# A change to a kernel

A Trainium2 kernel in raw Bass. Each change is traced through the code before it is run; then its result is given, and at the end why.

## The inputs

From the reference program:

~~~python
D_MODEL = 1024
BATCH = 1
SEQ = 512
DEPTH = 2
HEAD_DIM = 64
A_HEADS = 4
A_PATTERNS = ((128, 1), (512, 4), (2048, 16))
B_HEADS = 4
B_Q_RANK = 384
B_KV_RANK = 256
B_NOPE = 64
B_ROPE = 32
B_V = 64
C_Q_HEADS = 8
C_KV_HEADS = 2
GRID_W = 64
ROPE_THETA = 10000.0
REL_BUCKETS = 32
REL_MAX_DIST = 1024
D_FF = 4 * D_MODEL
Q_BLOCK = 128
EPS = 1e-6
NEG_BIG = -1e30
ALPHA = (2 * DEPTH) ** 0.25
BETA = (8 * DEPTH) ** -0.25
ADA_INIT = 0.1
A_W = A_HEADS * HEAD_DIM
IN_SIZES = (A_W, A_W, A_W,
            B_Q_RANK, B_KV_RANK, B_ROPE,
            C_Q_HEADS * HEAD_DIM, C_KV_HEADS * HEAD_DIM, C_KV_HEADS * HEAD_DIM)
IN_COLS = sum(IN_SIZES)
IN_SPLITS = tuple(int(v) for v in np.cumsum(IN_SIZES)[:-1])
MIX_OUT = A_W + B_HEADS * B_V + C_Q_HEADS * HEAD_DIM
kernel_name = 'hybrid_dilated_mla_axialgqa_encoder'
_drawn_inputs = setup_inputs
def setup_inputs(seed: int = 0) -> dict:
    key = jax.random.key(seed)
    ks = jax.random.split(key, 20)
    f32 = jnp.float32
    nrm = lambda k, shape, s: jax.random.normal(k, shape, f32) * s
    gain = lambda k, shape: 1.0 + 0.01 * jax.random.normal(k, shape, f32)
    return {
        'x': nrm(ks[0], (BATCH, SEQ, D_MODEL), 1.0),
        'c': nrm(ks[1], (BATCH, D_MODEL), 1.0),
        'w_ada': nrm(ks[2], (DEPTH, D_MODEL, 6 * D_MODEL), ADA_INIT * D_MODEL ** -0.5),
        'b_ada': nrm(ks[3], (DEPTH, 6 * D_MODEL), 0.01),
        'w_in': nrm(ks[4], (DEPTH, D_MODEL, IN_COLS), D_MODEL ** -0.5),
        'mla_q_norm': gain(ks[5], (DEPTH, B_Q_RANK)),
        'mla_w_uq': nrm(ks[6], (DEPTH, B_Q_RANK, B_HEADS * (B_NOPE + B_ROPE)), B_Q_RANK ** -0.5),
        'mla_kv_norm': gain(ks[7], (DEPTH, B_KV_RANK)),
        'mla_w_ukv': nrm(ks[8], (DEPTH, B_KV_RANK, B_HEADS * (B_NOPE + B_V)), B_KV_RANK ** -0.5),
        'gqa_q_norm': gain(ks[9], (DEPTH, HEAD_DIM)),
        'gqa_k_norm': gain(ks[10], (DEPTH, HEAD_DIM)),
        'rel_bias': nrm(ks[11], (REL_BUCKETS, A_HEADS), 0.5),
        'w_o': nrm(ks[12], (DEPTH, MIX_OUT, D_MODEL), BETA * MIX_OUT ** -0.5),
        'ln1_g': gain(ks[13], (DEPTH, D_MODEL)),
        'ln1_b': nrm(ks[14], (DEPTH, D_MODEL), 0.01),
        'w1': nrm(ks[15], (DEPTH, D_MODEL, D_FF), D_MODEL ** -0.5),
        'w2': nrm(ks[16], (DEPTH, D_FF, D_MODEL), BETA * D_FF ** -0.5),
        'ln2_g': gain(ks[17], (DEPTH, D_MODEL)),
        'ln2_b': nrm(ks[18], (DEPTH, D_MODEL), 0.01),
    }
def setup_inputs(seed=0):
    import zlib
    import numpy as np
    out = dict(_drawn_inputs(seed))
    spreads = {}
    factors = {'b_ada': 4.586,
     'mla_q_norm': 8.0,
     'mla_w_uq': 2.759,
     'mla_kv_norm': 8.0,
     'gqa_q_norm': 8.0,
     'gqa_k_norm': 8.0,
     'rel_bias': 3.589,
     'ln1_g': 3.778,
     'ln1_b': 3.781,
     'ln2_g': 3.9,
     'ln2_b': 3.82}
    for name, (base, spread) in spreads.items():
        noise = np.random.default_rng([zlib.crc32(name.encode()), seed]).standard_normal(out[name].shape)
        drawn = base * np.exp(spread * noise) if base else spread * noise
        out[name] = __import__('jax').numpy.asarray(drawn.astype(out[name].dtype))
    for name, factor in factors.items():
        out[name] = (out[name] * factor).astype(out[name].dtype)
    return out
~~~

## The kernel

This version passes the check below. Parts that the changes do not touch are left out, as marked.

~~~python
import concourse.bass as bass
from concourse import mybir
from contextlib import ExitStack
import numpy as np
D = 1024
S = 512
DEPTH = 2
P = 128
KT = D // P
TT = S // P
HD = 64
FF = 4 * D
# ... lines 13 to 35 left out
JOBS = [("lnp", 8, 0), ("lnq", 8, 0), ("cqa", 4, 0), ("cqkv", 4, 0), ("bcq", 4, 0), ("bckv", 4, 0),
        ("av", 4, 0), ("tc", 2, 2), ("tk", 1, 3), ("aqk", 4, 0), ("tkv", 1, 2), ("uq", 2, 2),
        ("uk", 2, 0), ("bv", 4, 0), ("adm", 2, 0), ("ad0", 2, 0),
        ("wo0", 0, 4), ("wo1", 0, 4), ("lnr", 8, 0), ("lns", 8, 0), ("w1", 4, 0)]
FIRST_LAYER_ONLY = ("ad0", "adm")
JOB = {name: i for i, (name, _, _) in enumerate(JOBS)}
CHAIN = [name for name, _, _ in JOBS if name not in FIRST_LAYER_ONLY]
EVICTS = {"bckv": "AAAA", "av": "AAAA", "tc": "AADD", "tk": "ADDD", "aqk": "AAAA", "tkv": "DDA", "uq": "AADD"}
READY = {"lnp": 8, "lnq": 8, "tc": 4, "tk": 4, "tkv": 3, "uq": 4, "uk": 2, "bv": 4, "lnr": 8, "lns": 8}
# ... lines 45 to 48 left out
B_LAYER = sum(READY.values())
HEADS = [("C", h) for h in range(8)] + [("A", h) for h in range(4)] + [("B", h) for h in range(4)]
NH = len(HEADS)
KV = [i // 4 if i < 8 else i - 6 for i in range(NH)]
NKV = KV[-1] + 1
UNITS = NH * TT
T_LAG, LO_LAG, PV_LAG = 3, 4, 6
# ... lines 56 to 64 left out
def a_at(l, name):
    return l * A_FIRST + sum(a for n, a, _ in JOBS[:JOB[name]] if l == 0 or n not in FIRST_LAYER_ONLY)
def relus_at(l, gm):
    mods = min(gm, 2) * WIDE + max(gm - 2, 0) if l == 0 else min(gm, 1) * WIDE
    return a_at(l, "w1") + 4 + 4 * gm + mods
def d_before(name):
    return sum(d for _, _, d in JOBS[:JOB[name]])
def ready_before(name):
    return sum(READY.get(n, 0) for n, _, _ in JOBS[:JOB[name]])
def trunk(nc, t_in, out, scratch):
    F32, F32R = mybir.dt.float32, mybir.dt.float32r
    ALU, ACT, AX = mybir.AluOpType, mybir.ActivationFunctionType, mybir.AxisListType
    with ExitStack() as ctx:
        usable = nc.sbuf_usable_end - nc.sbuf_base - 1024
        ctx.enter_context(nc.sbuf_tensor("arena", [P, usable // 4], F32))
# ... lines 80 to 133 left out
        vB = over("vB", [P, TT, 256], 38912)
# ... lines 135 to 146 left out
        krope = over("krope", [P, TT, ROPE], 92160)
        cst = over("cst", [P, TT, 640], 18432)
        rt1 = over("rt1", [P, 640], 28672)
        rt2 = over("rt2", [P, 640], 31232)
        rsq = over("rsq", [P, TT, 640], 45056)
        sq_cq = over("sq_cq", [P, TT, RQ], 55296)
        sq_ckv = over("sq_ckv", [P, TT, RKV], 61440)
        cqT_hi = over("cqT_hi", [P, 3, S], 45056, F32R)
        cqT_lo = over("cqT_lo", [P, 3, S], 51200, F32R)
        ckvT_hi = over("ckvT_hi", [P, 2, S], 57344, F32R)
        ckvT_lo = over("ckvT_lo", [P, 2, S], 61440, F32R)
        u_hi = over("u_hi", [P, 5, 512], 65536, F32R)
        u_raw = over("u_raw", [P, 5, 512], 75776)
        u_lo = over("u_lo", [P, 5, 512], 75776, F32R)
        cq = over("cq", [P, TT, RQ], 86016)
        lnrow = over("lnrow", [P, 2, D], 34816)
        lnx_g = nc.alloc_sbuf_tensor_at("lnx_g", [P, D], F32, offset=hT_at + 4 * 2 * S)
        lnx_b = nc.alloc_sbuf_tensor_at("lnx_b", [P, D], F32, offset=hT_at + 4 * KT * S + 4 * 2 * S)
        lnxrow = over("lnxrow", [P, 2, D], 0)
        h2_hi = over("h2_hi", [P, 2, 4, S], 0, F32R)
        h2_lo = over("h2_lo", [P, 2, 4, S], 16384, F32R)
        acc = over("acc", [P, TT, D], 43008)
        relu = over("relu", [P, 2, S], 59392)
        sqr = over("sqr", [P, 2, S], 63488)
        relb = over("relb", [32, 4, P], 0)
        rel = over("rel", [32, 4], 2048)
        onehot = over("onehot", [32, 1024], 4096)
        lncnt = over("lncnt", [P, 1024], 8192)
        frow = over("frow", [P, 4, 1024], 12288)
        bank = [ctx.enter_context(nc.psum_tensor(f"bank{i}", [P, 512], F32)) for i in range(8)]
# ... lines 177 to 187 stand in the diff
            return (ODD, EVEN, ODD) if u == 0 else (EVEN, ODD, EVEN)
        def ln_bank(job, k):
            return banks(JOB[job])[k // 2][:, 256 * (k % 2):256 * (k % 2) + 256]
        def pair_tmp(k):
            return tmp[:, (k % 4) // 2, 256 * (k % 2):256 * (k % 2) + 256]
        def pair_cols(p):
            return slice(256 * p, 256 * p + 256)
        def t_bank(u):
            return bank[(3, 4, 7)[u % 3]]
        def sem(name):
            return ctx.enter_context(nc.semaphore(name))
        c_in, rel_in, table_in, const_in, x_in, small_in, up_in, ln_in, lnx_in, ropec_in = map(
            sem, ("c_in", "rel_in", "table_in", "const_in", "x_in", "small_in", "up_in", "ln_in", "lnx_in",
                  "ropec_in"))
        slab_in = [sem(f"slab_in{i}") for i in range(RING)]
        ada_in = [sem(f"ada_in{i}") for i in range(2)]
        band_in = [sem(f"band_in{i}") for i in range(2)]
        band_out, stored = sem("band_out"), sem("stored")
        setup_pool, setup_dve, setup_act, setup_pe = map(sem, ("setup_pool", "setup_dve", "setup_act", "setup_pe"))
        slab_hi_done, slab_lo_done, slab_free = sem("slab_hi_done"), sem("slab_lo_done"), sem("slab_free")
        up_hi_done, up_lo_done = sem("up_hi_done"), sem("up_lo_done")
        ada_half, mod_ready = sem("ada_half"), sem("mod_ready")
        bank_ready, evac_act, evac_dve = sem("bank_ready"), sem("evac_act"), sem("evac_dve")
        aff_ready = sem("aff_ready")
        xhat_ready, xhat_high = sem("xhat_ready"), sem("xhat_high")
        x_ready = sem("x_ready")
        ht_ready = sem("ht_ready")
        csq_done, cms_done, crstd_done, c_roped = map(sem, ("csq_done", "cms_done", "crstd_done", "c_roped"))
        bms_done, brstd_done, kr_roped = sem("bms_done"), sem("brstd_done"), sem("kr_roped")
        wo_tile, ff_tile = sem("wo_tile"), sem("ff_tile")
# ... lines 218 to 236 left out
        def new_kv(i):
            return i == 0 or KV[i] != KV[i - 1]
# ... lines 239 to 255 left out
        def _(sp):
            sp.dma_start(c_col[:, 0, :], t_in["c_col"]).then_inc(c_in, 16)
            sp.dma_start(rel[:, :], t_in["rel_bias"]).then_inc(rel_in, 16)
            def ada_load(lay, col, half):
                src = t_in["w_ada"][lay, 512 * half:512 * half + 512, col].rearrange("(k p) n -> p k n", p=P)
                sp.dma_start(ada_w[:, half, :, :], src).then_inc(ada_in[half], 16)
                if half == 0:
                    sp.dma_start(ada_b[0:1, :], t_in["b_ada"][lay, :, col]).then_inc(ada_in[0], 16)
            sp.wait_ge(setup_pool, 1)
            for n in range(2 * AHEAD):
                if n >= 2:
                    sp.wait_ge(ada_half, n - 1)
                ada_load(0, slice(512 * (n // 2), 512 * (n // 2) + 512), n % 2)
                if n == 1:
                    sp.dma_start(onehot[:, :], t_in["onehot"]).then_inc(table_in, 16)
                    sp.dma_start(lncnt[:, :], t_in["lncnt"].broadcast_to([P, 1024])).then_inc(table_in, 16)
                if n == 3:
                    sp.dma_start(X[:, :, :], t_in["x"].rearrange("(t p) d -> p t d", p=P)).then_inc(x_in, 16)
                if n == 2 * AHEAD - 1:
                    sp.dma_start(ropeT[:, :, :], t_in["ropeT"]).then_inc(const_in, 16)
                    sp.dma_start(ropeK[:, :, :, :], t_in["ropeK"]).then_inc(const_in, 16)
            def slab(dst_slot, src, at):
                wait_apart(sp, slab_free, at)
                sp.dma_start(slab_raw[:, dst_slot, 0:src.shape[-1]], src).then_inc(slab_in[dst_slot], 16)
            for l in range(DEPTH):
                for i in range(PRE):
                    name, col, width = CHUNKS[i // 8]
                    k = i % 8
                    if name == "w_o":
                        k = WO_ORDER[k]
                    slab(i % RING, t_in[name][l, k * P:(k + 1) * P, col:col + width], l * SLABS + i + 1)
                    if i == 7:
                        wait_apart(sp, aff_ready, l * 2 + 1)
                        sp.dma_start(colpack[:, :], t_in["colpack"][l]).then_inc(small_in, 16)
# ... lines 290 to 298 stand in the diff
                            sp.wait_ge(ada_half, 2 * AHEAD + n - 1)
                            col = 512 * ADA_COLS[n // 2]
                            ada_load(0, slice(col, col + 512), n % 2)
                    if l == 0 and i != 55:
                        ada_loads()
                    if i == 55:
                        wait_apart(sp, slab_free, l * SLABS + RING + 8 * (A_QK + 1))
                        if l > 0:
                            sp.dma_start(lnx_g[:, :], t_in["ln_rows"][l, 0:1, :].broadcast_to([P, D])
                                         ).then_inc(lnx_in, 16)
                            sp.dma_start(lnx_b[:, :], t_in["ln_rows"][l, 1:2, :].broadcast_to([P, D])
                                         ).then_inc(lnx_in, 16)
                        sp.wait_ge(ada_half, 2 * (LAST_AT if l else AHEAD + 4))
                        for h in range(4):
                            if h >= 2:
                                wait_apart(sp, maxed, l * UNITS + 4 * (7 + h))
                            src = bass.AP(tensor=scratch.tensor, offset=scratch.offset + h * P * 1024 + 127,
                                          ap=[[1023, P], [1, 896]])
                            sp.dma_start(bands[h % 2][:, :], src).then_inc(band_in[h % 2], 16)
                        if l == 0:
                            sp.wait_ge(maxed, 48)
                            ada_loads()
                        if l > 0:
                            wait_apart(sp, head_ready, l * NH + 13)
                            for j in range(2):
                                sp.dma_start(lnxrow[:, j, :], t_in["ln_rows"][l, j:j + 1, :].broadcast_to([P, D])
                                             ).then_inc(lnx_in, 16)
                wait_apart(sp, y_ready, l * NH + NH)
                sp.dma_start(lnrow[:, 0, :], t_in["ln_rows"][l, 2:3, :].broadcast_to([P, D])).then_inc(ln_in, 16)
                sp.dma_start(lnrow[:, 1, :], t_in["ln_rows"][l, 3:4, :].broadcast_to([P, D])).then_inc(ln_in, 16)
                def w1_slabs(g, at, slot):
                    for k in range(8):
                        slab(slot + k, t_in["w1"][l, k * P:(k + 1) * P, bass.ds(g * 512, 512)], at + k)
                def w2_slabs(g, at, slots):
                    for slot in slots:
                        slab(slot, t_in["w2"][l, bass.ds(g * 512 + slot % 4 * P, P),
# ... lines 335 to 367 left out
            sp.dma_start(lnrow[:, 0, :], t_in["ln_last"][0:1, :].broadcast_to([P, D])).then_inc(ln_in, 16)
            sp.dma_start(lnrow[:, 1, :], t_in["ln_last"][1:2, :].broadcast_to([P, D])).then_inc(ln_in, 16)
# ... lines 370 to 382 left out
        def _(pool):
# ... lines 384 to 398 left out
            for l in range(DEPTH):
# ... lines 400 to 438 left out
                for u in range(UNITS):
# ... lines 440 to 446 left out
                    if l > 0 and u == AFFINE_FROM:
                        pool.wait_ge(bank_ready, l * B_LAYER + 16)
# ... lines 449 to 453 left out
                wait_apart(pool, bank_ready, l * B_LAYER + B_LAYER)
# ... lines 455 to 489 left out
        def _(act):
            act.wait_ge(c_in, 16)
            act.activation(c_col[:, 1, :], c_col[:, 0, :], ACT.Exp, scale=-1.0).then_inc(setup_act, 1)
            for b in range(AHEAD):
                act.wait_ge(mod_ready, b + 1)
                act.activation(mods[:, 4 * b:4 * b + 4], bank[b][:, 0:4], ACT.Copy,
# ... lines 496 to 501 left out
            for l in range(DEPTH):
# ... lines 503 to 507 left out
                def evac(dst, src, **kw):
                    act.activation(dst, src, ACT.Copy, **kw).then_inc(evac_act, 1)
                def ln_evac(job, which, k, l=l):
                    p = int(job in ("lnq", "lns"))
                    act.wait_ge(bank_ready, l * B_LAYER + ready_before(job) + k // 2 * 2 + 2)
# ... lines 513 to 519 left out
                    act.activation(pair_tmp(k), ln_bank(job, k), ACT.Identity, **move).then_inc(evac_act, 1)
# ... lines 521 to 551 left out
                def gates_evac():
                    for b in range(2):
                        act.wait_ge(mod_ready, AHEAD + 4 + b + 1)
                        evac(gate[:, 0, 512 * b:512 * b + 512], banks(JOB["ad0"])[b][:, :], bias=1.0)
                def mods_evac():
                    act.wait_ge(mod_ready, AHEAD + 4)
                    src = banks(JOB["adm"])[0]
                    evac(mods[:, 16:24], src[:, 0:8])
                    evac(mods[:, 24:32], src[:, 8:16], bias=1.0)
                if l == 0:
                    norm_entry("lnp", 0, 0, 384)
                for k in range(8):
                    ln_evac("lnq", 0, k)
                for i in range(8, 16):
                    split(i, 384)
                for k in range(6):
                    split(16 + k, 384)
                    if k == 1:
                        act.wait_ge(band_out, 16)
                        slab_job_done(C_QA)
                        for t in range(TT):
                            evac(cst[:, t, 0:384], banks(JOB["cqa"])[t][:, 0:384])
                act.wait_ge(up_in, l * 32 + 32)
                for j in range(5):
                    act.activation(u_hi[:, j, :], u_raw[:, j, :], ACT.Copy).then_inc(up_hi_done, 1)
                slab_job_done(C_QKV)
                for t in range(TT):
                    src = banks(JOB["cqkv"])[t]
                    act.activation(cst[:, t, 384:640], src[:, 0:256], ACT.Copy)
                    evac(vC[:, t, :], src[:, 256:384])
                act.wait_ge(evac_act, a_at(l, "bcq"))
# ... lines 583 to 589 left out
                for t in range(TT):
                    evac(cq[:, t, :], banks(JOB["bcq"])[t][:, 0:RQ])
                act.wait_ge(evac_act, a_at(l, "bckv"))
# ... lines 593 to 604 left out
                for t in range(TT):
                    src = banks(JOB["bckv"])[t]
                    act.activation(ckv[:, t, :], src[:, 0:RKV], ACT.Copy)
                    evac(krope[:, t, :], src[:, RKV:RKV + ROPE])
                act.wait_ge(evac_act, a_at(l, "av"))
# ... lines 610 to 621 left out
                for t in range(TT):
                    evac(vA[:, t, :], banks(JOB["av"])[t][:, 0:256])
                for b in range(2):
                    act.wait_ge(bank_ready, l * B_LAYER + ready_before("tc") + 2 + b + 1)
                    evac(qC[:, b, :], banks(JOB["tc"])[b][:, :])
                    split(42 + b, 512)
                act.wait_ge(bank_ready, l * B_LAYER + ready_before("tk") + 1)
                evac(kC[:, :], banks(JOB["tk"])[0][:, :])
                split(44, 512)
                for b in range(3):
                    act.wait_ge(bank_ready, l * B_LAYER + ready_before("tk") + b + 2)
                    act.activation(cqT_hi[:, b, :], banks(JOB["tk"])[1 + b][:, :], ACT.Copy,
# ... lines 634 to 639 left out
                for b in range(4):
                    evac(qkA[:, b, :], banks(JOB["aqk"])[b][:, :], scale=SC_A if b < 2 else 1.0)
                for b in range(2):
                    act.wait_ge(bank_ready, l * B_LAYER + ready_before("tkv") + b + 1)
                    act.activation(ckvT_hi[:, b, :], banks(JOB["tkv"])[b][:, :], ACT.Copy,
                                   scale=colpack[:, 35 + b:36 + b]).then_inc(bT_hi_done, 1)
                act.wait_ge(bank_ready, l * B_LAYER + ready_before("tkv") + 3)
                for h in range(4):
                    ins = act.activation(kB[64:96, h, :], banks(JOB["tkv"])[2][0:32, :], ACT.Copy)
                ins.then_inc(evac_act, 1)
                for k in range(6, 8):
                    split(48 + k, 512)
                for b in range(2):
                    act.wait_ge(bank_ready, l * B_LAYER + ready_before("uq") + b + 1)
                    src = banks(JOB["uq"])[b]
                    act.activation(qB[0:64, 2 * b, :], src[0:64, :], ACT.Copy, scale=SC_B)
                    evac(qB[0:64, 2 * b + 1, :], src[64:128, :], scale=SC_B)
                def v_src(i):
                    m, h = HEADS[i]
                    if m == "C":
                        return vC[:, :, 64 * (h // 4):64 * (h // 4) + 64]
                    return (vA if m == "A" else vB)[:, :, 64 * h:64 * h + 64]
                def prepare_k(i):
                    ks, ksrc, for_hi, _ = head_k(i)
                    for at, to in for_hi:
                        ins = act.activation(k_hi[to, ks, :], ksrc[at, :], ACT.Copy)
                    ins.then_inc(k_hi_done, 1)
                def prepare_q(i):
                    s, qs, at, _ = head_q(i)
                    act.activation(q_hi[at, s, :], qs[at, :], ACT.Copy).then_inc(head_hi, 1)
                act.wait_ge(bank_ready, l * B_LAYER + ready_before("uq") + 4)
                act.wait_ge(evac_act, a_at(l, "uk"))
                prepare_k(0)
                prepare_q(0)
                for b in range(2):
                    act.wait_ge(bank_ready, l * B_LAYER + ready_before("uk") + b + 1)
# ... lines 676 to 685 stand in the diff
                        m, _ = HEADS[s // TT]
                        act.wait_ge(maxed, l * UNITS + s + 1)
                        if s >= 4:
                            act.wait_ge(transposed, l * UNITS + s - 3)
                        src = prob[:, s % 4, :] if m == "A" else bank[s % 3][:, :]
# ... lines 691 to 696 stand in the diff
                    if 0 <= u < UNITS:
                        act.wait_ge(transposed, l * UNITS + u + 1)
                        half = u // 2
                        if half >= 2 and u % 2 == 0:
                            act.wait_ge(pv_done, l * (UNITS // 2) + half - 1)
                        act.activation(pt_hi[:, half % 2, :, (u % 2) * P:(u % 2) * P + P],
                                       t_bank(u)[:, :].rearrange("p (k q) -> p k q", k=TT), ACT.Copy
                                       ).then_inc(pt_hi_done, 1)
                    i = s // TT
                    if s % TT == 2 and 2 <= i:
                        j = i - 2
                        act.wait_ge(pv_done, l * (UNITS // 2) + 2 * (j + 1))
                        kt, hf = OUT_AT[j]
                        if (kt, hf) == (2, 0):
                            act.wait_ge(x_ready, l * 8 + 4)
                        act.activation(hT_hi[64 * hf:64 * hf + 64, kt, :], bank[6 - j % 2][0:64, :], ACT.Copy
                                       ).then_inc(y_hi_done, 1)
                    if s % TT == 0 and i + 1 < NH:
# ... lines 715 to 721 stand in the diff
                    if s % TT == 3 and i + 2 < NH and new_kv(i + 2):
                        act.wait_ge(scored, l * UNITS + 4 * (i + 1))
                        prepare_k(i + 2)
                for i in range(56, 64):
                    split(i, 512)
                    if l == 0 and i == 60:
                        gates_evac()
                norm_entry("lnr", 1, 64, 512, l, lambda t: norm_low(0, t))
                for k in range(8):
                    ln_evac("lns", 1, k)
                R0 = SLABS // RING
                ROUND = (PRE + 8) // RING
                for k in range(4):
                    act.wait_ge(slab_in[k], (l * R0 + (ROUND + 1)) * 16)
                    act.activation(slab_hi[:, k, :], slab_raw[:, k, :], ACT.Copy).then_inc(slab_hi_done, 1)
                act.wait_ge(slab_free, l * SLABS + RING + PRE + 8)
                for f in range(4):
                    if f >= 2:
                        act.wait_ge(h2_ready, l * 32 + f - 1)
                    act.activation(relu[:, f % 2, :], banks(JOB["w1"])[f][:, :], ACT.Relu).then_inc(evac_act, 1)
                def mod_evac(set_, dst, at):
                    act.wait_ge(mod_ready, at + 2)
                    if isinstance(dst, int):
                        for b in range(2):
                            evac(gate[:, dst, 512 * b:512 * b + 512], set_[3 - b][:, :], bias=1.0)
                    else:
                        evac(mods[:, dst], set_[3][:, 0:8])
                def mlp_step(gm, u, mod=None):
                    for k in range(4, 8):
                        act.wait_ge(slab_in[k], (l * R0 + gm * 2 + (ROUND + 1)) * 16)
# ... lines 752 to 756 left out
                    for f in range(4):
                        act.wait_ge(h2_ready, l * 32 + gm * 4 + (4 + f - 1 if f >= 2 else 4))
                        act.activation(relu[:, f % 2, :], ff_sets(u)[0][f][:, :], ACT.Relu).then_inc(evac_act, 1)
# ... lines 760 to 777 left out
                if l < DEPTH - 1:
                    norm_entry("lnp", 0, 0, 384, l + 1, lambda t: norm_low(1, t))
# ... lines 780 to 791 left out
        def _(dve):
# ... lines 793 to 809 left out
            for blk in range(AHEAD):
# ... lines 811 to 821 left out
                dve.tensor_tensor(frow[:, blk, 0:512], bank[6][:, :], lncnt[:, 0:512], ALU.add)
                dve.tensor_tensor(frow[:, blk, 512:1024], bank[7][:, :], lncnt[:, 512:1024], ALU.add
# ... lines 824 to 828 left out
            for l in range(DEPTH):
# ... lines 830 to 842 left out
                def ht_low(job, k, l=l):
                    p = int(job in ("lnq", "lns"))
                    dve.wait_ge(evac_act, a_at(l, job) + k + 1)
# ... lines 846 to 863 left out
                if l == 0:
                    for k in range(4):
                        split(k, 384)
                    ht_low("lnp", 0)
                    for k in range(4):
                        ht_low("lnp", k + 1)
                        split(4 + k, 384)
                    for k in range(5, 8):
                        ht_low("lnp", k)
                for k in range(8):
                    ht_low("lnq", k)
# ... lines 875 to 924 left out
                dve.wait_ge(evac_act, a_at(l, "bckv") + 4)
# ... lines 926 to 942 left out
                for b in range(2, 4):
                    dve.wait_ge(bank_ready, l * B_LAYER + ready_before("tc") + b - 1)
# ... lines 945 to 947 left out
                for b in range(3):
                    dve.wait_ge(bT_hi_done, l * 5 + b + 1)
                    dve.scalar_tensor_tensor(out=cqT_lo[:, b, :], in0=banks(JOB["tk"])[1 + b][:, :],
                                             scalar=colpack[:, 32 + b:33 + b], in1=f32(cqT_hi[:, b, :]),
# ... lines 952 to 958 left out
                for j in range(5):
                    dve.tensor_tensor(u_lo[:, j, :], u_raw[:, j, :], f32(u_hi[:, j, :]), ALU.subtract
# ... lines 961 to 966 left out
                for b in range(2):
                    dve.wait_ge(bT_hi_done, l * 5 + 3 + b + 1)
                    dve.scalar_tensor_tensor(out=ckvT_lo[:, b, :], in0=banks(JOB["tkv"])[b][:, :],
                                             scalar=colpack[:, 35 + b:36 + b], in1=f32(ckvT_hi[:, b, :]),
# ... lines 971 to 973 left out
                for b in range(2):
                    dve.wait_ge(bank_ready, l * B_LAYER + ready_before("uq") + 2 + b + 1)
                    ins = dve.tensor_tensor(tmp[:, b, :], banks(JOB["uq"])[2 + b][:, :], ropeT[:, b, :], ALU.mult)
                    ins.then_inc(evac_dve, 1)
                def rope_of_q(h):
                    if h == 0:
                        dve.wait_ge(evac_dve, l * D_LAYER + d_before("uk"))
# ... lines 981 to 984 left out
                def v_src(i):
# ... lines 986 to 988 left out
                    return (vA if m == "A" else vB)[:, :, 64 * h:64 * h + 64]
# ... lines 990 to 994 left out
                def prepare_q(i):
                    s, qs, at, to = head_q(i)
                    dve.wait_ge(head_hi, l * NH + i + 1)
# ... lines 998 to 1001 left out
                for s in range(ATT_STEPS):
                    if s < UNITS:
# ... lines 1004 to 1007 left out
                        if m == "A":
# ... lines 1009 to 1012 left out
                            dve.tensor_tensor_reduce(prob[:, s % 4, :], bank[s % 3][:, :],
                                                     bands[h % 2][:, 384 - P * qt:896 - P * qt], -1.0, 3.0e38,
                                                     ALU.add, ALU.min, smax[:, s % 4, 0:1]).then_inc(maxed, 1)
                        else:
                            dve.tensor_reduce(smax[:, s % 4, 0:1], bank[s % 3][:, :], AX.X, ALU.max, negate=True
# ... lines 1018 to 1035 left out
                    if s % TT == 3 and 2 <= i:
                        j = i - 2
                        dve.wait_ge(y_hi_done, l * NH + j + 1)
                        kt, hf = OUT_AT[j]
                        dve.tensor_tensor(hT_lo[64 * hf:64 * hf + 64, kt, :], bank[6 - j % 2][0:64, :],
                                          f32(hT_hi[64 * hf:64 * hf + 64, kt, :]), ALU.subtract).then_inc(y_ready, 1)
                    if s % TT == 1 and i + 1 < NH:
                        prepare_q(i + 1)
                    if s % TT == 0 and 1 <= i and i + 1 < NH and new_kv(i + 1):
                        prepare_k(i + 1)
                    if s % TT == 3 and i < NH and new_kv(i):
# ... lines 1047 to 1094 left out
                dve.wait_ge(evac_act, a_at(l, "ad0"))
# ... lines 1096 to 1116 left out
                dve.wait_ge(evac_act, a_at(l, "wo0"))
                dve.wait_ge(slab_free, l * SLABS + RING + 56)
                gated[0] = d_before("wo0")
                for t in range(TT):
                    residual(banks(JOB["wo0"])[t], 0, t, 0)
                dve.wait_ge(wo_tile, l * 2 + 1)
                for t in range(2):
                    residual(banks(JOB["wo1"])[t], 0, t, 1)
# ... lines 1125 to 1127 left out
                norm_exit(0, "lnr", 64, 512, lambda t: banks(JOB["wo1"])[t],
                          lambda: dve.wait_ge(wo_tile, l * 2 + 2),
                          lambda: dve.wait_ge(slab_free, l * SLABS + RING + 64), l)
                for k in range(8):
                    ht_low("lns", k)
# ... lines 1133 to 1136 left out
                def square_relu(u, f, at):
                    dve.wait_ge(evac_act, at)
# ... lines 1139 to 1149 left out
                for f in range(4):
                    square_relu(0, f, a_at(l, "w1") + f + 1)
# ... lines 1152 to 1210 left out
                dve.wait_ge(evac_act, relus_at(l, 1))
# ... lines 1212 to 1226 left out
                if l < DEPTH - 1:
                    dve.wait_ge(evac_act, relu_at)
# ... lines 1229 to 1255 left out
                if l < DEPTH - 1:
# ... lines 1257 to 1263 left out
                    norm_exit(1, "lnp", 0, 384, lambda t: ff_bank(t, 1), lambda: ff_done(3), all_done, l + 1)
# ... lines 1265 to 1297 left out
        def _(pe):
# ... lines 1299 to 1306 left out
            for b in range(AHEAD):
                pe.wait_ge(setup_dve, 2 + b)
                pe.matmul(bank[6][:, :], relb[:, b, :], onehot[:, 0:512], start=True, stop=True)
                pe.matmul(bank[7][:, :], relb[:, b, :], onehot[:, 512:1024], start=True, stop=True
                          ).then_inc(setup_pe, 1)
                pe.wait_ge(ada_half, 2 * b + 2)
                mod_cols(bank[b], ada_sum[:, b, :])
            pe.wait_ge(setup_dve, 2 + AHEAD)
            pe.wait_ge(setup_act, 1 + AHEAD)
            for l in range(DEPTH):
                def free_after(job):
                    prev = CHAIN[CHAIN.index(job) - 1]
                    a, d = a_at(l, prev), l * D_LAYER + d_before(prev)
                    if a:
                        pe.wait_ge(evac_act, a)
                    if d:
                        pe.wait_ge(evac_dve, d)
                def bank_free(job, b):
                    prev = CHAIN[CHAIN.index(job) - 2]
                    if b < len(EVICTS[prev]):
                        nth = EVICTS[prev][:b + 1].count(EVICTS[prev][b])
                        if EVICTS[prev][b] == "A":
                            pe.wait_ge(evac_act, a_at(l, prev) + nth)
                        else:
                            pe.wait_ge(evac_dve, l * D_LAYER + d_before(prev) + nth)
                def three(dst, a_hi, a_lo, w_hi, w_lo, first, last):
                    pe.matmul(dst, a_hi, w_hi, start=first, stop=False)
                    pe.matmul(dst, a_hi, w_lo, start=False, stop=False)
                    return pe.matmul(dst, a_lo, w_hi, start=False, stop=last)
# ... lines 1336 to 1338 left out
                def by_token(set_, slot, width, a_hi, a_lo, first, last):
                    for t in range(TT):
                        ins = three(set_[t][:, 0:width], a_hi[:, t * P:(t + 1) * P], a_lo[:, t * P:(t + 1) * P],
                                    slab_hi[:, slot, 0:width], slab_lo[:, slot, 0:width], first, last)
                    ins.then_inc(slab_free, 1)
                def by_column(set_, slot, a_hi, a_lo, first, last):
                    for c in range(4):
                        ins = three(set_[c][:, :], slab_hi[:, slot, c * P:(c + 1) * P],
                                    slab_lo[:, slot, c * P:(c + 1) * P], a_hi, a_lo, first, last)
                    ins.then_inc(slab_free, 1)
                def transpose_x(job, which, ks, l=l):
                    p = int(job in ("lnq", "lns"))
                    for k in ks:
                        if p and k % 2 == 0:
                            pe.wait_ge(evac_act, a_at(l, "lns" if which else "lnq") - 8 + k + 2)
# ... lines 1354 to 1359 left out
                        ins.then_inc(bank_ready, 1)
# ... lines 1361 to 1370 left out
                def first_chunk():
                    for p in range(2):
                        pe.wait_ge(evac_dve, l * D_LAYER - (0 if p else 2)) if l else None
                        for k in range(8):
# ... lines 1375 to 1377 left out
                            for t in (2 * p, 2 * p + 1):
                                ins = three(banks(JOB["cqa"])[t][:, 0:384], hT_hi[:, k, t * P:(t + 1) * P],
# ... lines 1380 to 1383 left out
                            elif k == 6:
                                transpose_x("lnq", 0, range(4))
                        if p == 0:
                            transpose_x("lnq", 0, range(4, 8))
                def wo_second():
                    free_after("wo1")
                    for p in range(2):
                        for k in range(8):
# ... lines 1392 to 1394 left out
                            for t in (2 * p, 2 * p + 1):
                                ins = three(banks(JOB["wo1"])[t][:, :], hT_hi[:, kt, t * P:(t + 1) * P],
# ... lines 1397 to 1400 left out
                            if p == 1:
                                ins.then_inc(slab_free, 1)
                                if k == 5:
                                    free_after("lnr")
                                    transpose_x("lnr", 1, range(8))
                def first_group():
                    def columns(p, ks, cs):
                        for k in ks:
# ... lines 1409 to 1411 left out
                            for c in cs:
                                ins = three(banks(JOB["w1"])[c][:, pair_cols(p)], slab_hi[:, k, c * P:(c + 1) * P],
# ... lines 1414 to 1417 left out
                    pe.wait_ge(evac_dve, l * D_LAYER + d_before("wo1") + 2)
                    columns(0, range(3), (0, 1))
                    pe.wait_ge(evac_dve, l * D_LAYER + d_before("wo1") + 4)
                    columns(0, range(3), (2, 3))
                    columns(0, range(3, 7), range(4))
                    transpose_x("lns", 1, range(4))
                    columns(0, range(7, 8), range(4))
                    transpose_x("lns", 1, range(4, 8))
                    columns(1, range(8), range(4))
                def gates_job():
                    for b in range(2):
                        pe.wait_ge(ada_half, 2 * (AHEAD + 4 + b) + 2)
                        pe.matmul(banks(JOB["ad0"])[b][:, :], ones[:, :], ada_sum[:, b, :], start=True, stop=True
                                  ).then_inc(mod_ready, 1)
                def mods_job(b):
                    pe.wait_ge(exped, UNITS - 2)
                    pe.wait_ge(ada_half, 2 * (AHEAD + b) + 2)
                    mod_cols(banks(JOB["adm"])[0], ada_sum[:, b, :], 4 * b)
                if l == 0:
                    transpose_x("lnp", 0, range(8))
# ... lines 1438 to 1443 left out
                for b in (2, 3, 0, 1):
# ... lines 1445 to 1449 left out
                    ins.then_inc(bank_ready, 1)
                for b in range(4):
                    bank_free("tk", b)
                    for t in range(TT):
                        if b == 1:
                            pe.wait_ge(cq_scaled, l * TT + t + 1)
                        src = cst[:, t, 512:640] if b == 0 else cq[:, t, (b - 1) * P:b * P]
                        ins = pe.transpose(banks(JOB["tk"])[b][:, t * P:(t + 1) * P], src, ident[:, :])
                    ins.then_inc(bank_ready, 1)
                for k in range(8):
                    slab_ready(l * SLABS + 8 * A_QK + k + 1)
                    for c in range(4):
                        if k == 0:
                            bank_free("aqk", c)
                        ins = three(banks(JOB["aqk"])[c][:, :], slab_hi[:, k, c * P:(c + 1) * P],
                                    slab_lo[:, k, c * P:(c + 1) * P], hT_hi[:, k, :], hT_lo[:, k, :], k == 0, k == 7)
                    ins.then_inc(slab_free, 1)
                pe.wait_ge(kr_roped, l + 1)
                for b in range(3):
                    bank_free("tkv", b)
                    for t in range(TT):
                        if b == 0:
                            pe.wait_ge(ckv_scaled, l * TT + t + 1)
                        w = P if b < 2 else ROPE
                        src = ckv[:, t, b * P:b * P + P] if b < 2 else krope[:, t, :]
                        ins = pe.transpose(banks(JOB["tkv"])[b][0:w, t * P:(t + 1) * P], src, ident[:, :])
                    ins.then_inc(bank_ready, 1)
                pe.wait_ge(up_hi_done, l * 5 + 5)
                pe.wait_ge(up_lo_done, l * 5 + 5)
                pe.wait_ge(evac_dve, l * D_LAYER + d_before("tk") + 3)
# ... lines 1480 to 1504 stand in the diff
                    i, qt = divmod(u, TT)
                    m, _ = HEADS[i]
                    if qt == 0:
                        pe.wait_ge(head_ready, l * NH + i + 1)
                    if u >= 3:
                        pe.wait_ge(exped, l * UNITS + u - 2)
                    dst = bank[u % 3][:, :]
                    q = slice(qt * P, qt * P + P)
                    s, ks = i % 2, KV[i] % 2
                    if m == "B":
                        ins = three(dst, q_hi[0:96, s, q], q_lo[0:96, s, q], k_hi[0:96, ks, :], k_lo[0:96, ks, :],
                                    True, True)
                    else:
                        at = head_q(i)[2] if m == "A" else slice(0, P)
                        pe.matmul(dst, q_hi[:, s, q], k_hi[:, ks, :], start=True, stop=False)
# ... lines 1520 to 1530 stand in the diff
                        pe.wait_ge(normed, l * UNITS + u + 1)
                        if u >= 3:
                            pe.wait_ge(pt_ready, l * UNITS + u - 2)
                        for k in range(TT):
                            ins = pe.transpose(t_bank(u)[:, k * P:(k + 1) * P], prob[:, u % 4, k * P:(k + 1) * P],
                                               ident[:, :])
                        ins.then_inc(transposed, 1)
                    half, odd = divmod(s - PV_LAG, 2)
                    if 0 <= half < UNITS // 2:
                        i = half // 2
                        if not odd:
                            pe.wait_ge(pt_ready, l * UNITS + 2 * half + 2)
                            pe.wait_ge(v_ready, l * NKV + KV[i] + 1)
                            if half % 2 == 0 and i >= 2:
                                pe.wait_ge(y_ready, l * NH + i - 1)
                        dst = bank[6 - i % 2][0:64, (half % 2) * 256:(half % 2) * 256 + 256]
                        vs, ps = KV[i] % 2, half % 2
                        for k in (2 * odd, 2 * odd + 1):
                            ins = three(dst, v_hi[:, vs, k, :], v_lo[:, vs, k, :], pt_hi[:, ps, k, :], pt_lo[:, ps, k, :],
                                        k == 0, k == TT - 1)
                        if odd:
                            ins.then_inc(pv_done, 1)
                def wo_first():
                    free_after("wo0")
                    pe.wait_ge(y_ready, l * NH + NH - 1)
                    for k in range(8):
                        if k == 7:
                            pe.wait_ge(y_ready, l * NH + NH)
                        slab_ready(l * SLABS + 8 * WO0 + k + 1)
                        by_token(banks(JOB["wo0"]), k, 512, hT_hi[:, WO_ORDER[k], :], hT_lo[:, WO_ORDER[k], :],
                                 k == 0, k == 7)
                        if l == 0 and k == 6:
                            pe.wait_ge(evac_act, a_at(l, "ad0"))
# ... lines 1564 to 1567 left out
                wait_apart(pe, evac_act, a_at(l, "w1"))
                def w2_half(set_, gm, u, j, at, mod=None, more=False):
                    for f in range(4):
                        slab_ready(at + f + 1)
                        for t in range(TT):
                            if mod is not None and f == 0 and t == 2:
                                pe.wait_ge(evac_act, mod)
                            ins = three(set_[t][:, :], h2_hi[:, u, f, t * P:(t + 1) * P],
# ... lines 1576 to 1578 left out
                def mlp_step(gm, u, relu_at, mod=None, wide=False, more=False):
# ... lines 1580 to 1589 left out
                    pe.wait_ge(evac_act, relu_at + 4)
# ... lines 1591 to 1607 left out
                def last_group(tiles, j, f):
                    slot = 4 * j + f
                    slab_ready(l * SLABS + SLABS - 8 + slot + 1)
                    for t in tiles:
                        ins = three(ff_bank(t, j)[:, :], h2_hi[:, 1, f, t * P:(t + 1) * P],
# ... lines 1613 to 1624 left out
                if l < DEPTH - 1:
                    for f in range(4):
                        last_group((2, 3), 0, f)
                    for f in range(4):
                        last_group((2, 3), 1, f)
                        if f == 1:
                            pe.wait_ge(evac_dve, l * D_LAYER + D_LAST + 4)
                            transpose_x("lnp", 0, range(8), l + 1)
# ... lines 1633 to 1664 left out
def kernel(x, c, w_ada, b_ada, w_in, mla_q_norm, mla_w_uq, mla_kv_norm, mla_w_ukv, gqa_q_norm, gqa_k_norm,
           rel_bias, w_o, ln1_g, ln1_b, w1, w2, ln2_g, ln2_b):
# ... lines 1667 to 1678 left out
    arrays = {
        "x": g(x)[0], "c_col": g(c).reshape(KT, P).T, "w_ada": g(w_ada), "b_ada": g(b_ada)[:, None, :],
        "w_in": g(w_in), "w_o": g(w_o), "w1": g(w1), "w2": g(w2),
        "w_uq": g(mla_w_uq)[:, :, uq_cols], "w_ukv": g(mla_w_ukv)[:, :, ukv_cols],
# ... lines 1683 to 1692 left out
    t_in, maps = {}, {}
    for name, a in arrays.items():
        a = np.ascontiguousarray(a)
        maps[f"in_{name}"] = a
        t_in[name] = nc.dram_tensor(f"in_{name}", a.shape, mybir.dt.from_np(a.dtype), kind="ExternalInput").ap()
    out = nc.dram_tensor("out_x", (S, D), mybir.dt.float32, kind="ExternalOutput").ap()
    scratch = nc.dram_tensor("bias_rows", (4, P, 1024), mybir.dt.float32).ap()
    trunk(nc, t_in, out, scratch)
    r = run_bass_kernel_spmd(nc, [maps], core_ids=[0])
    return r.results[0]["out_x"][None]
~~~

## The check

Each version is built for the chip and then run in the instruction-level simulator with its race detector on. The run must end, and the outputs must be finite and agree with the reference within bounds. A version can fail by a data race, a semaphore race, a deadlock, NaN or inf, wrong values, a read of memory that it has not written, or a refusal by the build. The simulator fills memory that was never written with NaN and refuses most reads of bytes that still belong to an earlier tile.

## Change 1, to the kernel above

~~~diff
--- before.py
+++ after.py
@@ -177,11 +177,12 @@
         LOW, HIGH = bank[:4], bank[4:]
         EVEN = [bank[i] for i in (0, 1, 4, 5)]
         ODD = [bank[i] for i in (2, 3, 6, 7)]
-        SETS = {"lnp": LOW, "lnq": LOW, "ad0": bank[:2], "adm": [bank[1]],
-                "bv": [bank[i] for i in (6, 7, 4, 5)], "wo0": ODD, "wo1": EVEN, "lnr": ODD, "lns": ODD, "w1": EVEN}
+        SETS = {"lnp": LOW, "lnq": LOW, "ad0": bank[:2], "adm": [bank[1]], "wo0": ODD, "wo1": EVEN, "lnr": ODD, "lns": ODD, "w1": EVEN}
         def banks(job):
             name = JOBS[job][0]
             return SETS[name] if name in SETS else LOW if CHAIN.index(name) % 2 else HIGH
+        def value_bank(t):
+            return bank[6 - t // 2][:, 256 * (t % 2):256 * (t % 2) + 256]
         def ff_bank(t, j):
             return (ODD if j else EVEN)[t]
         def ff_sets(u):
@@ -290,9 +291,9 @@
                         sp.dma_start(growrow[:, :], t_in["growrow"][l].broadcast_to([P, 256])).then_inc(small_in, 16)
                         sp.dma_start(ropeC[:, :, :, :], t_in["ropeC"]).then_inc(ropec_in, 16)
                     if i == 9:
-                        sp.dma_start(u_raw[:, 0:3, :], t_in["w_uq"][l].rearrange("(k p) n -> p k n", p=P)
+                        sp.dma_start(u_raw[:, 2:5, :], t_in["w_uq"][l].rearrange("(k p) n -> p k n", p=P)
                                      ).then_inc(up_in, 16)
-                        sp.dma_start(u_raw[:, 3:5, :], t_in["w_ukv"][l].rearrange("(k p) n -> p k n", p=P)
+                        sp.dma_start(u_raw[:, 0:2, :], t_in["w_ukv"][l].rearrange("(k p) n -> p k n", p=P)
                                      ).then_inc(up_in, 16)
                     def ada_loads(i=i):
                         for n in ADA_LOADS.get(i, ()):
@@ -676,10 +677,7 @@
                     src = banks(JOB["uk"])[b]
                     act.activation(kB[0:64, 2 * b, :], src[0:64, :], ACT.Copy)
                     evac(kB[0:64, 2 * b + 1, :], src[64:128, :])
-                for t in range(TT):
-                    act.wait_ge(bank_ready, l * B_LAYER + ready_before("bv") + t + 1)
-                    evac(vB[:, t, :], banks(JOB["bv"])[t][:, 0:256])
-                act.wait_ge(evac_act, a_at(l, "adm"))
+                act.wait_ge(evac_act, a_at(l, "bv"))
                 act.wait_ge(evac_dve, l * D_LAYER + d_before("wo0"))
                 for s in range(ATT_STEPS):
                     if s < UNITS:
@@ -691,6 +689,10 @@
                         act.activation(prob[:, s % 4, :], src, ACT.Exp, bias=smax[:, s % 4, 0:1],
                                        scale=-1.0 if m == "A" else 1.0, accum_out=smax[:, s % 4, 1:2]
                                        ).then_inc(exped, 1)
+                    if s in (1, 2):
+                        for t in (2 * s - 2, 2 * s - 1):
+                            act.wait_ge(bank_ready, l * B_LAYER + ready_before("bv") + t + 1)
+                            evac(vB[:, t, :], value_bank(t))
                     if l == 0 and s == UNITS + 5:
                         mods_evac()
                     u = s - T_LAG
@@ -715,7 +717,7 @@
                         if i >= 1:
                             act.wait_ge(scored, l * UNITS + 4 * i)
                         prepare_q(i + 1)
-                    if s % TT == 2 and i < NH and new_kv(i):
+                    if s % TT == (2 if i else 3) and i < NH and new_kv(i):
                         if i >= 2:
                             act.wait_ge(pv_done, l * (UNITS // 2) + 2 * (i - 1))
                         act.activation(v_hi[:, KV[i] % 2, :, :], v_src(i), ACT.Copy).then_inc(v_hi_done, 1)
@@ -1480,25 +1482,26 @@
                 for c in range(4):
                     bank_free("uq", c)
                     for k in range(3):
-                        ins = three(banks(JOB["uq"])[c][:, :], u_hi[:, k, c * P:(c + 1) * P],
-                                    u_lo[:, k, c * P:(c + 1) * P], cqT_hi[:, k, :], cqT_lo[:, k, :], k == 0, k == 2)
+                        ins = three(banks(JOB["uq"])[c][:, :], u_hi[:, 2 + k, c * P:(c + 1) * P],
+                                    u_lo[:, 2 + k, c * P:(c + 1) * P], cqT_hi[:, k, :], cqT_lo[:, k, :], k == 0, k == 2)
                     ins.then_inc(bank_ready, 1)
                 pe.wait_ge(evac_dve, l * D_LAYER + d_before("tkv") + 2)
                 for c in range(2):
                     for k in range(2):
-                        ins = three(banks(JOB["uk"])[c][:, :], u_hi[:, 3 + k, c * P:(c + 1) * P],
-                                    u_lo[:, 3 + k, c * P:(c + 1) * P], ckvT_hi[:, k, :], ckvT_lo[:, k, :],
+                        ins = three(banks(JOB["uk"])[c][:, :], u_hi[:, k, c * P:(c + 1) * P],
+                                    u_lo[:, k, c * P:(c + 1) * P], ckvT_hi[:, k, :], ckvT_lo[:, k, :],
                                     k == 0, k == 1)
                     ins.then_inc(bank_ready, 1)
-                pe.wait_ge(evac_act, a_at(l, "uq"))
-                for t in range(TT):
-                    if t >= 2:
-                        pe.wait_ge(evac_act, a_at(l, "uk") + t - 1)
-                    for k in range(2):
-                        ins = three(banks(JOB["bv"])[t][:, 0:256], ckvT_hi[:, k, t * P:(t + 1) * P],
-                                    ckvT_lo[:, k, t * P:(t + 1) * P], u_hi[:, 3 + k, 256:512], u_lo[:, 3 + k, 256:512],
-                                    k == 0, k == 1)
-                    ins.then_inc(bank_ready, 1)
+                def values_job():
+                    pe.wait_ge(evac_act, a_at(l, "uq"))
+                    for t in range(TT):
+                        if t >= 2:
+                            pe.wait_ge(evac_act, a_at(l, "uk") + 2)
+                        for k in range(2):
+                            ins = three(value_bank(t), ckvT_hi[:, k, t * P:(t + 1) * P],
+                                        ckvT_lo[:, k, t * P:(t + 1) * P], u_hi[:, k, 256:512],
+                                        u_lo[:, k, 256:512], k == 0, k == 1)
+                        ins.then_inc(bank_ready, 1)
                 pe.wait_ge(evac_act, a_at(l, "uk"))
                 pe.wait_ge(evac_dve, l * D_LAYER + d_before("wo0"))
                 def score(u):
@@ -1520,11 +1523,13 @@
                         ins = pe.matmul(dst, q_hi[at, s, q], k_lo[at, ks, :], start=False, stop=True)
                     ins.then_inc(scored, 1)
                 for s in range(ATT_STEPS):
+                    if s == 3:
+                        values_job()
                     if s < UNITS:
                         score(s)
                     elif l == 0 and s < UNITS + 4:
                         mods_job(s - UNITS)
-                    if s == T_LAG:
+                    if s == PV_LAG:
                         pe.wait_ge(evac_act, a_at(l, "adm"))
                     u = s - T_LAG
                     if 0 <= u < UNITS:
~~~

### Trace

1. The hunks, in order.
 - SETS loses "bv". `value_bank(t)` maps t=0,1 to the two 256-column halves of bank 6 and t=2,3 to the halves of bank 5.
 - The SP loads put w_uq in u_raw slots 2..4 and w_ukv in slots 0..1.
 - On ACT the vB evacuations leave the place before the attention loop. The wait before the loop drops from a_at "adm" to a_at "bv".
 - In the ACT loop, s=1 evacuates t=0,1 and s=2 evacuates t=2,3.
 - The v_hi copy of head 0 moves from s=2 to s=3.
 - On PE, the uq and uk indices follow the new slots, and bv becomes `values_job()`, called at s=3 before score(3). The "adm" wait moves from s=3 to s=6.

2. Slots of u. w_uq has three 128-row blocks, and `u_raw[:, 2:5, :]` holds three; w_ukv has two in 0:2. uq reads `u_hi[:, 2 + k` for k=0..2, while uk and values read `k` in 0..1. ACT waits `up_in, l * 32 + 32`, which is both loads, before splitting all five slots. PE waits `up_hi_done` and `up_lo_done` at l*5+5. The renaming is consistent.

3. Lifetime of u and ckvT. The values job now reads u_hi bytes 65536..69632, u_lo 75776..79872 and ckvT 57344..65536 after scores 0..2, while ACT may already be writing prob. Do attention buffers lie on those bytes? The offsets of prob, q_hi, k_hi and pt_hi are in lines left out, so this cannot be settled. Moving the kv weights to slots 0..1 suggests that the upper slots overlap attention buffers.

4. Could it deadlock? PE runs score(0), score(1) and score(2) without waiting on exped, because that wait needs u >= 3. It then enters values_job. Its first wait is a_at "uq". Its second, at t >= 2, is a_at "uk" + 2, which equals a_at "bv" because uk has two ACT evacuations. ACT has passed a_at "bv" itself before its loop. ACT at s=1 waits maxed 2 and bank_ready +1, +2; at s=2 it waits maxed 3 and then +3, +4. All these are met by work that PE issues with no need of those evacuations. Then score(3) waits exped 1, already given at ACT s=0. No cycle appears.

5. Counts. The order of evac_act in the loop is four vB increments at s=1,2, then mods_evac at s=UNITS+5 for l=0. That matches JOBS, "bv" 4 before "adm" 2. bank_ready still gets four for bv after uk. PE's wait at s=6 for a_at "adm" means all four evacuations. The counts hold.

6. Who held banks 5 and 6 before? CHAIN places tkv at index 10, so HIGH: banks 4, 5, 6. uk, index 12, uses 4 and 5. Bank 6 of tkv is evacuated by ACT's kB copies, whose last increment is inside a_at "uq", so t=0,1 may write. Bank 5 of uk is freed by a_at "uk" + 2 before t=2. Closed.

7. Who comes next on those and neighbouring banks? PV starts at s=6 with `bank[6 - i % 2]`, behind the moved wait. Transposes at s=3,4,5 use banks 3, 4, 7. Bank 4 (uk) is freed by the t >= 2 wait in values_job, earlier in the PE stream. Bank 3 (uq) is freed by evac_dve d_before "wo0". Bank 7 was last used by tk, index 8, long drained. Moving the "adm" wait to s=6 is sound.

8. Does ACT read a value bank while PE still writes it? The evacuation reads `act.wait_ge(bank_ready, ... + t + 1)` and then `evac(vB[:, t, :], value_bank(t))`. For t=0 it waits for one increment only, the end of the t=0 matmuls. PE goes on with t=1 at once: its next six matmuls write `bank[6][:, 256:512]`, on the same 128 partitions. ACT reads `bank[6][:, 0:256]`. Columns differ, bank and quadrants do not. The Trainium skill's PSUM page says that a TensorE write and a ScalarE read of one bank and quadrant collide even at disjoint columns, and that the guard must go by bank.

9. Is there another order that closes step 8? ACT's earlier waits at s=1 are maxed 2 (scores 0 and 1 reduced) and exped's own program order. None follows the t=1 matmuls. PE waits on no vB evacuation between t=0 and t=1. The same holds for t=2 read against t=3 written in bank 5: ACT waits +3 and PE's t=3 only waits a_at "uk" + 2. Nothing orders either pair. By contrast `ln_evac`, which also shares a bank between two halves, waits `k // 2 * 2 + 2`, both halves. The old bv had one bank per t, so +t+1 was enough there.

10. Would timing hide it? ACT arrives at t=0 after two max reductions and two exponentials, while PE reaches values right after score(2). PE could well have finished t=1 by then. A detector that judges by order still sees an unordered pair; one that only looks at simultaneous cycles, or at overlapping bytes, might not.

11. The has_written bits. t=1 begins with start (k == 0), clearing the bits of bank 6, but t=0's group has already stopped, and data are not cleared. Values stay right.

12. vB readers. ACT's own copy of vB for i=12 waits pv_done, and PV waits a_at "adm", so the writes have completed. v_lo on DVE follows v_hi_done. Head 0 uses vC, so shifting its copy to s=3 is harmless: PV needs v_ready only at s=6.

13. Weighing. Everything but bank sharing closes, apart from the unseen overlays of step 3. The per-tile wait of step 8 leaves a TensorE write and a ScalarE read of one PSUM bank unordered, twice per layer. The forecast is a data race in the form of a PSUM bank conflict on bank 6, met in layer 0. The remaining doubt is whether the detector catches it when ACT arrives late.

Verdict before the run: it fails with a data race (chance of passing: 34 in 100).

### Result

The version failed with a data race.

~~~text
PsumBankConflict: PSUM bank conflict (core 0): Activation READ(bank6) and the earlier PE WRITE(bank6) both use PSUM bank 6, partitions 0-31, and nothing orders them: the earlier instruction is PE instruction #742 and engine Activation is only synchronized with PE instructions through #736.
Prior Instruction I-9059 :  PE Matmult out=[dt.float32@bank6_set+256:[[512, 128], [1, 256]]] in=[dt.float32r@u_hi_108_set+768:[[2560, 128], [1, 256]], dt.float32r@ckvT_lo_107_set+640:[[1024, 128], [1, 128]]] start_tensor_calc=False stop_tensor_calc=True tile_size=(128, 128) tile_position=(0, 0)  update:S[bank_ready]++1
Current Instruction I-2717 : ACT Activation wait:S[bank_ready]>=34 out=[dt.float32@vB_83_set:[[1024, 128], [1, 256]]] in=[dt.float32@bank6_set:[[512, 128], [1, 256]], 0, 1, 0] func=ActivationFunctionType.Copy  update:S[evac_act]++1
~~~

## Trying a fix

Step 8 found it. In layer 0, ready_before("bv") is 33, so Activation's `bank_ready>=34` covers t=0 through PE #736; the six t=1 matmuls end at #742, writing `bank6_set+256`. Waiting for both halves orders them, and bank 5's likewise.

~~~diff
--- before.py
+++ after.py
@@ -692,5 +692,5 @@
                     if s in (1, 2):
                         for t in (2 * s - 2, 2 * s - 1):
-                            act.wait_ge(bank_ready, l * B_LAYER + ready_before("bv") + t + 1)
+                            act.wait_ge(bank_ready, l * B_LAYER + ready_before("bv") + t // 2 * 2 + 2)
                             evac(vB[:, t, :], value_bank(t))
                     if l == 0 and s == UNITS + 5:
~~~

In layer 0 the waits become 35, 35, 37 and 37, so each read follows both halves of its bank. All four increments come from `values_job()`, which waits for no vB evacuation, so no cycle arises, and no count changes. The remaining risk is hidden: attention buffers in left-out lines may overlay u or ckvT, which PE now reads during attention. The placement of the weights in slots 0 and 1 suggests that this was provided for. Chance of passing: 85 in 100.

The patched version passed the check.

The pass confirms that waiting for both halves removes the reported conflict. It cures the fault and orders the bank 5 pair too, but no run tested that pair alone. It gives up only the overlap of one half's evacuation with the other half's matmuls in the same bank, which was the fault. The printed lines show no other place to mend. The forecast's remark on overlays was a guess at left-out lines. The patched version was not run on a chip.

## Why change 1 failed

The deciding rule is the one on the Trainium skill's PSUM page: order a TensorE write and a ScalarE read by bank and quadrant, not by columns. The passing kernel was protected because `bv` gave each tile its own bank, `(6, 7, 4, 5)`.

On a chip, if the accesses overlap, the page states `PSUM_COLLISION` and wrong read data; whether they would overlap was not run.

The trace in hindsight. Steps 8 and 9 decided it, and they hold. The result settles step 10's doubt: the detector judges by order, and it objects to disjoint columns of one bank. Step 3 rested on left-out offsets, and step 12's words "v_lo on DVE follows v_hi_done" on left-out DVE lines; the patched version, which keeps those parts, passed, so the simulator showed no fault there. The bank 5 pair named in step 9 was not reported, and the patched wait orders it.

To carry over. When tiles that had a PSUM bank each are packed two to a bank, check that every matmul into that bank on the reader's quadrants is ordered against the read, either counted by the reader's wait or held back until the read is done, and not only the matmuls into the reader's own columns.
